# A change to a kernel

A Trainium2 kernel in raw Bass. Each change is traced through the code before it is run; then its result is given, and at the end why.

## The inputs

From the reference program:

~~~python
D_MODEL = 1024
BATCH = 1
SEQ = 512
DEPTH = 2
GRID_W = 64
CTX_LEN = 256
N_MIXERS = 3
CHUNK = 64
CONV_K = 3
Q_BLOCK = 128
ROPE_BASE = 10000.0
EPS = 1e-6
ADA_CHUNKS = 6
GDN_HEADS = 8
GDN_HEAD_K = 128
GDN_HEAD_V = 128
GDN_KW = GDN_HEADS * GDN_HEAD_K
GDN_VW = GDN_HEADS * GDN_HEAD_V
GDN_IN = 2 * GDN_KW + 2 * GDN_VW + 4 * GDN_HEADS
SSD_INNER = 2 * D_MODEL
SSD_HEAD_DIM = 64
SSD_HEADS = SSD_INNER // SSD_HEAD_DIM
SSD_GROUPS = 8
SSD_STATE = 128
SSD_GN = SSD_GROUPS * SSD_STATE
SSD_CONV_CH = SSD_INNER + 2 * SSD_GN
SSD_IN = SSD_INNER + SSD_CONV_CH + 2 * SSD_HEADS
MLA_HEADS = 16
MLA_NOPE = 64
MLA_ROPE = 32
MLA_V = 64
MLA_Q_RANK = 768
MLA_KV_RANK = 256
MLA_IN = MLA_Q_RANK + MLA_KV_RANK + MLA_ROPE
N_EXPERTS = 16
EXPERT_FF = 1024
EC_CAPACITY = 2
F32 = jnp.float32
FOX_HEADS = 8
FOX_HEAD_DIM = 64
FOX_WIDTH = FOX_HEADS * FOX_HEAD_DIM
POOL_WINDOWS = (2, 4, 8, 16)
POOL_GROUPS = len(POOL_WINDOWS)
POOL_WIDTH = D_MODEL - FOX_WIDTH
LRU_WIDTH = D_MODEL
def setup_inputs(seed=0):
    out = dict(first_inputs(seed))
    for name, value in second_inputs(seed + 1).items():
        if name != "x":
            out[name + "_2"] = value
    return out
def setup_inputs(seed=0):
    import zlib
    import numpy as np
    out = dict(_drawn_inputs(seed))
    spreads = {}
    factors = {'gdn_norm_g': 2.979,
     'ssd_conv_b': 3.357,
     'ssd_d': 3.058,
     'od_b_a_2': 58.953,
     'od_b_x_2': 25.003,
     'norm2_g': 2.932}
    for name, (base, spread) in spreads.items():
        noise = np.random.default_rng([zlib.crc32(name.encode()), seed]).standard_normal(out[name].shape)
        drawn = base * np.exp(spread * noise) if base else spread * noise
        out[name] = __import__('jax').numpy.asarray(drawn.astype(out[name].dtype))
    for name, factor in factors.items():
        out[name] = (out[name] * factor).astype(out[name].dtype)
    return out
~~~

## The kernel

This version passes the check below. Parts that the changes do not touch are left out, as marked.

~~~python
from contextlib import ExitStack, contextmanager
import numpy as np
import concourse.bass as bass
from concourse import mybir
F32 = mybir.dt.float32
U32 = mybir.dt.uint32
ALU = mybir.AluOpType
ACT = mybir.ActivationFunctionType
AX = mybir.AxisListType
P = 128
D = 1024
KT = D // P
HALF_K = KT // 2
NX, NC = 512, 256
T = NX + NC
TC, TX = NC // P, NX // P
TT = TC + TX
EPS = 1e-6
SLOT = 4096
GH, GK = 8, 128
SH, SP_, SG, SN = 32, 64, 8, 128
SR = SH // SG
SI = SH * SP_
# ... lines 24 to 26 left out
FH, FD = 8, 64
WINDOWS = (2, 4, 8, 16)
DFF = 2816
# ... lines 30 to 34 left out
ORDER = (tuple(range(TT)), tuple(reversed(range(TC))) + tuple(reversed(range(TC, TT))))
class Marks:
    def __init__(self, sem, *names):
        self.sem, self.names = sem, names
# ... lines 39 to 42 left out
class StepMarks:
    def __init__(self, sem, steps):
        self.sem, self.steps = sem, steps
# ... lines 46 to 48 left out
class Ring:
    def __init__(self, nc, ctx, slots):
        self.slots = slots
        self.buf = ctx.enter_context(nc.sbuf_tensor("weight_ring", [P, slots, SLOT], F32))
        self.extra = []
        self.arrived = [nc.alloc_semaphore(name=f"weights_arrived_{s}") for s in range(slots + MOST_EXTRA)]
        self.used = [nc.alloc_semaphore(name=f"weights_used_{s}") for s in range(slots + MOST_EXTRA)]
        self.loads, self.index, self.issued = [], {}, 0
        self.slot, self.before, self.times, self.turn = [], [], [], []
        self.last, self.count, self.turns, self.next = {}, {}, {}, 0
    def plan(self, name, source, slot=None):
        n = len(self.loads)
        if slot is None:
            slot = self.next
# ... lines 63 to 67 left out
        self.count[slot] = self.count.get(slot, 0) + len(self.loads[n])
# ... lines 69 to 77 left out
    def parts(self, n):
        slot, sources = self.slot[n], self.loads[n]
# ... lines 80 to 91 left out
    def wait(self, pe, name):
        n = self.index[name]
        pe.wait_ge(self.arrived[self.slot[n]], 16 * self.times[n])
    def claim(self, engine, name):
        n = self.index[name]
        engine.wait_ge(self.used[self.slot[n]], self.turn[self.before[n]])
    def done(self, engine, name):
        n = self.index[name]
        engine.wait_ge(self.used[self.slot[n]], self.turn[n])
    def used_up(self, name):
        return self.used[self.slot[self.index[name]]]
    def feed(self, sp, last):
        end = -1 if last is None else self.index[last]
# ... lines 105 to 111 stand in the diff
            for target, source in zip(self.parts(n) if self.loads[n] else (), self.loads[n]):
                sp.dma_start(target, source).then_inc(self.arrived[slot], 16)
            self.issued += 1
class Core:
    def __init__(self, nc, ctx, dram):
        self.nc, self.ctx, self.dram = nc, ctx, dram
        self.bank = [ctx.enter_context(nc.psum_tensor(f"bank{i}", [P, 512], F32)) for i in range(8)]
        self.stages, self.buffers, self.ended = 0, 0, []
    def sb(self, ctx, name, *shape):
        self.buffers += 1
        return ctx.enter_context(self.nc.sbuf_tensor(f"{name}_b{self.buffers}", [P, *shape], F32))
    @contextmanager
    def stage(self, *names):
        self.stages += 1
        sems = [self.nc.alloc_semaphore(name=f"{n}_s{self.stages}") for n in names]
# ... lines 127 to 140 left out
KEPT = 4
def place_constants(core):
    nc, ctx, dram = core.nc, core.ctx, core.dram
    core.ident = core.sb(ctx, "ident", P)
    core.ones = core.sb(ctx, "ones", P)
    core.tri = core.sb(ctx, "tri", 2, P)
    core.strict = core.sb(ctx, "strict", 2, P)
    core.level = core.sb(ctx, "level", len(LEVELS), P)
    core.iota = core.sb(ctx, "iota", 2 * CAPX)
    core.zero = core.sb(ctx, "zero", 1)
    core.eps = core.sb(ctx, "eps", 1)
    core.col0, at = {}, 0
    for name, _ in VECTORS:
        core.col0[name] = at
        at += int(np.prod(dram[name].shape)) // P
    core.cols = core.sb(ctx, "cols", at)
    width = {n: int(np.prod(dram[n].shape)) for n in HEADED}
    core.heads = core.sb(ctx, "heads", sum(width.values()))
    core.head, first = {}, 0
    for n in HEADED:
        core.head[n] = core.heads[:, first:first + width[n]]
        first += width[n]
    core.c2 = core.sb(ctx, "c2", KT, 2)
# ... lines 164 to 215 left out
def columns(core, name, index=0, count=KT):
# ... lines 217 to 220 left out
def ada_multiply(core, pe, bank, name, lane=0, first=True, last=True):
# ... lines 222 to 245 left out
class Renorm:
# ... lines 247 to 249 left out
    def __init__(self, core, own, sems, groups, X, ready, bank, junk, xn=None, hT=None, factor=None, shift=None, M=None,
                 gain=None, residual=True, scalar_rows=(0,), free=None):
        names = (self.POST if M else ()) + (self.PRE if hT else ())
        self.sem = dict(zip(names, sems))
        self.core, self.groups, self.X, self.M, self.gain, self.residual = core, groups, X, M, gain, residual
        self.ready, self.bank, self.junk, self.xn, self.hT = ready, bank, junk, xn, hT
        self.factor, self.shift, self.scalar_rows, self.free = factor, shift, scalar_rows, free
        n = sum(len(g) for g in groups)
        self.ss, self.rms, self.inv = (core.sb(own, x, n) for x in ("sum_squares", "rms", "inverse_rms"))
        if M:
            self.post_ss, self.post_rms, self.post_inv = (core.sb(own, x, n) for x in (
                "post_squares", "post_rms", "post_inverse"))
        self.junked = 0
# ... lines 263 to 272 left out
    def square(self, act, source, sums, n, sem):
        if self.junked:
            act.wait_ge(*self.junked)
        act.activation(self.junk, source, ACT.Square, accum_out=sums[:, n:n + 1]).then_inc(sem, 1)
# ... lines 277 to 351 left out
    def turn(self, pe, g, after=None):
# ... lines 353 to 391 left out
    def __init__(self, core, own, sems, groups, X, ready, bank, junk, M, gain, hT=None, factor=None):
        Renorm.__init__(self, core, own, (), groups, X, ready, bank, junk, hT=None, factor=factor, M=None, gain=gain)
        self.sem = dict(zip(self.POST + (self.PRE if hT else ()), sems))
        self.M, self.hT = M, hT
        n = sum(len(g) for g in groups)
        self.early_ss, self.post_ss, self.post_rms, self.post_inv = (core.sb(own, x, n) for x in (
            "early_squares", "post_squares", "post_rms", "post_inverse"))
        self.diagonal = core.sb(own, "inverse_diagonal", n, P) if hT else None
# ... lines 400 to 456 left out
    hT = core.sb(own, "hT", KT, T)
    groups = [[t, t + 1] for t in range(0, TT, 2)]
# ... lines 459 to 462 left out
        xn = core.sb(inner, "xn", TT, D)
        junk = core.sb(inner, "squares", D)
# ... lines 465 to 523 left out
def norm_rows(core, X, groups, sources, hT, factor, shift, xn, last_load, gain_source=None):
# ... lines 525 to 530 left out
        junk = core.sb(own, "squares", D)
# ... lines 532 to 585 left out
        junk = core.sb(own, "squares", 2, D)
# ... lines 587 to 673 left out
CONV_BANKS = 4
HALF_CV = CV // 2
class ConvTable:
    def __init__(self, units, sides):
        self.units, self.slots, self.place, self.made = units, [], {}, []
        firsts = products = combined = 0
        for u, (_, _, _, kind, _) in enumerate(units):
            parts = [("tile", 0, h) for h in range(2)] + [("tile", 1, h) for h in range(2)]
            if kind == "late":
                parts = [("late", side, 0) for side in range(2)]
            elif u:
                parts = [("product", x, 0) for x in CONV_ORDER]
            order = []
            second = 2 if len(parts) == 4 else 4
            for n, part in enumerate(parts):
                if n in (0, second) and 2 * u + (n > 0) < sides:
                    order.append(("side", 2 * u + (n > 0), 0))
                if n == 0 and sides and u == sides // 2:
                    order.append(("sides", 0, 0))
                order.append(part)
            for part in order:
                if part[0] not in ("side", "sides"):
                    products += 1
                self.place[u, part] = (len(self.slots), products)
                self.slots.append((u, part))
            self.made.append((firsts, combined))
            if self.seven(u):
                firsts += 1
                combined += len(CONV_MADE)
# ... lines 703 to 715 left out
        slot = self.place[u, part][0] - CONV_BANKS
        return self.slots[slot] if slot >= 0 else None
def conv_project(core, hT, units, taps, bias, last_load, token_blocks, S, side=(), complete=False, skip=None, chain=None, claim=None):
# ... lines 719 to 1189 left out
    def __init__(self, core, own, n, tokens, banks):
        self.core, self.n = core, n
        self.lane = 32 if n <= 32 else 64
        self.tiles = P // self.lane
        self.runs = [(i * (tokens // len(banks)), (i + 1) * (tokens // len(banks))) for i in range(len(banks))]
        self.banks = [core.bank[b] for b in banks]
        self.pad = core.sb(own, "narrow_weight", KT, self.lane)
        self.pick = core.sb(own, "narrow_pick", n)
        self.parts = core.sb(own, "narrow_parts", tokens)
# ... lines 1199 to 1228 left out
    def __init__(self, core, ctx, tag, heads):
        self.heads = heads
        self.step = core.sb(ctx, f"{tag}_step", TT, 2, heads)
        self.g = core.sb(ctx, f"{tag}_g", TT, 2, heads)
        self.cum = core.sb(ctx, f"{tag}_cum", TT, 2, heads)
        self.from_start = core.sb(ctx, f"{tag}_from_start", TT, 2, heads)
        self.to_end = core.sb(ctx, f"{tag}_to_end", TT, 2, heads)
        self.whole = core.sb(ctx, f"{tag}_whole", TT, 2, heads)
# ... lines 1237 to 1239 left out
    def __init__(self, core, own, load, H, bias, a_log, dec, with_beta):
        n = 2 * H
        self.core, self.load, self.H, self.n, self.bias, self.a_log, self.dec = core, load, H, n, bias, a_log, dec
        self.with_beta = with_beta
        self.first = n if with_beta else 0
        width = self.first + n
        self.narrow = Narrow(core, own, width, T, (6, 7))
        self.x, self.ax, self.ex = (core.sb(own, name, TT, n) for name in ("gate_x", "gate_abs", "gate_exp"))
        self.a = core.sb(own, "gate_a", n)
        self.acc = core.bank[4][:, 0:TT * width].rearrange("p (t n) -> p t n", n=width)
        self.sums = core.bank[6][:, 0:TT * n].rearrange("p (t d h) -> p t d h", d=2, h=H)
        self.wholes = core.bank[7][:, 0:TT * n].rearrange("p (t n) -> p t n", n=n)
    def begin(self, sems):
        (self.laid, self.multiplied, self.copied, self.turned, self.on_vector, self.on_scalar, self.summed) = sems
# ... lines 1254 to 1319 left out
GQ = 4
def delta_scan(core, qT, kT, V, O, dec, h0, last_load):
# ... lines 1322 to 1339 left out
    with ExitStack() as own, core.stage("pe_f", "pe_b", "dve_f", "dve_b", "act_f", "act_b", "pool_f", "pool_b",
# ... lines 1341 to 1354 left out
        UW = core.sb(own, "d_uv", 2, 2, GQ, TOP)
# ... lines 1356 to 1365 left out
        S = core.sb(own, "d_state", 2, GQ, P)
# ... lines 1367 to 1565 left out
        def _(act):
            for s in steps():
# ... lines 1568 to 1586 left out
                for d in (FWD, BWD):
                    if own_gram(d, s):
                        before = ORDER[d][s] - KEPT
                        wait(act, dvm[d], s, "ge")
                        for e in (FWD, BWD):
                            if before >= 0:
                                wait(act, dvm[e], ORDER[e].index(before), "ge")
# ... lines 1594 to 1617 left out
        def _(dve):
# ... lines 1619 to 1674 left out
            for s in steps():
# ... lines 1676 to 1690 left out
                for size in LEVELS[1:]:
                    for d in (FWD, BWD):
# ... lines 1693 to 1705 left out
                        else:
                            for r in range(2):
                                half = by_two(UW[:, d, 0])[:, :, r, :]
# ... lines 1709 to 1712 left out
                for d in (FWD, BWD):
# ... lines 1714 to 1720 left out
                    dve.tensor_tensor(S[:, d], S[:, d], wide(dec.whole, d, t), ALU.mult).then_inc(dvm[d].sem, 1)
                    wait(dve, pem[d], s, "state")
                    wait(dve, dvm[d], s, "fade")
                    dve.tensor_tensor(S[:, d], S[:, d], B[d][3], ALU.add).then_inc(dvm[d].sem, 1)
# ... lines 1725 to 1729 left out
BLOCK_PLACE = {1: (0, 0), 2: (1, 0), 6: (1, 1), 5: (2, 0), 7: (2, 1), 3: (3, 0), 4: (3, 1)}
def block_sums(core, own):
    return core.sb(own, "weight_block_sums", 4, HALF_K, 256)
def as_block_sums(x):
    return x.rearrange("p a b -> p (a b)")[:, 0:4 * HALF_K * 256].rearrange("p (i k n) -> p i k n", i=4, n=256)
def begin_plain(core, pe, src, name, tile, side, count):
    core.ring.wait(pe, name)
# ... lines 1737 to 1743 stand in the diff
    ring = core.ring
    HN = 256
    loads = [(j, r, load, n // 2, sum(m for _, m in group[:r])) for j, group in enumerate(groups)
             for r, (load, n) in enumerate(group)]
    units = [(i, p) for i in range(len(loads)) for p in range(pairs)]
    u0 = len(units) - pairs
# ... lines 1750 to 1756 stand in the diff
            engine.wait_ge(moved, 2 * (u0 + g) + q + 1)
        def rows_ready_early(engine, u):
# ... lines 1759 to 1762 left out
        steps = tail.steps(core, own, tail_sems, row_groups, rows_ready, tail_bank) if tail else None
# ... lines 1764 to 1767 left out
        if heads:
            heads.begin(own, tail_sems, [[tiles[p], tiles[p + pairs]] for _, p in units], [loads[i][0] for i, _ in units],
                        moved, combined)
        def tokens(i):
            _, _, _, h, at = loads[i]
            a, b = slice(0, half), slice(half, 2 * half)
            return src[:, at:at + h, a], src[:, at + h:at + 2 * h, a], src[:, at:at + h, b], src[:, at + h:at + 2 * h, b]
# ... lines 1775 to 1781 stand in the diff
            return [w[:, a:a + h, n:n + HN] for a in (0, h) for n in (0, HN)]
        def pair_bank(u, i):
# ... lines 1784 to 1861 left out
        def evacuate(engine, u, links):
# ... lines 1863 to 1869 left out
            for side, tile in enumerate((p, p + pairs)):
# ... lines 1871 to 1875 left out
                evac(engine, linked, j, r, tiles[tile], part).then_inc(moved, 1)
# ... lines 1877 to 1937 left out
        def _(dve):
# ... lines 1939 to 1948 left out
            def add_third(i):
# ... lines 1950 to 1952 left out
                dve.tensor_tensor(sums(i)[2], A11, A21, ALU.subtract).then_inc(token_sums, 1)
# ... lines 1954 to 1966 left out
            def combine(u):
# ... lines 1968 to 1984 left out
                if units[u][1] == pairs - 1:
                    dve.sem_inc(ring.used_up(loads[units[u][0]][2]), 1)
# ... lines 1987 to 2045 left out
class JoinTail:
    def __init__(self, core, own, X, M, gain_source, hT=None, factor=None, out=None, following=None):
        self.following = following
        self.core, self.X, self.M, self.gain_source, self.hT = core, X, M, gain_source, hT
        self.factor, self.out = factor, out
        self.gain = core.sb(own, "gain_row", D)
        self.junk = core.sb(own, "squares", D)
# ... lines 2053 to 2056 left out
        hT = self.hT
# ... lines 2058 to 2060 left out
    def begin_next(self, pe, steps, c):
        if c == 0:
            steps.wait_moved(pe, 0)
            self.core.ring.wait(pe, self.following)
# ... lines 2065 to 2079 left out
class RouteTail:
    def __init__(self, core, X, source, first, xn, hT, junk, keep=False):
        self.core, self.X, self.source, self.first, self.xn, self.hT, self.junk = core, X, source, first, xn, hT, junk
        self.keep = keep
# ... lines 2084 to 2087 left out
    def steps(self, core, own, sems, groups, ready, bank):
        self.rows_loaded, self.normed_stored, *self.rows_stored = sems[:5]
        self.groups = groups
        def free(engine, g, q):
            if self.in_place(g):
                engine.wait_ge(self.rows_stored[g], 32)
        return Renorm(core, own, sems[5:], groups, self.row, ready, bank, self.junk,
# ... lines 2095 to 2109 left out
    def store_normed(self, sp, steps, g):
        for q, n, t in steps.rows(g):
            steps.wait_scaled(sp, g, q)
            sp.dma_start(self.core.h_dram[t * P:(t + 1) * P, :], steps.xn(g, q, t)).then_inc(self.normed_stored, 16)
# ... lines 2114 to 2120 left out
    def end(self, sp, groups):
# ... lines 2122 to 2125 left out
class Heads:
    NAMES = ("gate_spread", "gate_copied", "head_squared", "head_mean", "head_rooted", "head_inverse", "gated",
             "gated_turned", "turned_on_scalar", "turned_on_vector")
    def __init__(self, core, own, y, yT, gate, streams, first):
        self.core, self.y, self.yT, self.gate, self.streams, self.first = core, y, yT, gate, streams, first
        self.z = core.sb(own, "z_part", 4, 512)
        self.following = None
        self.evacuated = 0
# ... lines 2134 to 2136 left out
        self.tiles, self.cols, self.moved, self.combined = tiles, cols, moved, combined
# ... lines 2138 to 2154 left out
    def evacuate(self, act, linked, j, r, t, part):
# ... lines 2156 to 2177 left out
class DeltaHeads(Heads):
    def __init__(self, core, own, y, yT, gate):
        super().__init__(core, own, y, yT, gate, 2, 0)
        self.ss = core.sb(own, "head_sums", TT * GH)
        self.rms = core.sb(own, "head_rms", TT * GH)
        self.inv = core.sb(own, "head_inverse", TT * GH)
        self.junk = core.sb(own, "head_squares", GK)
    def start_scalar(self, act, part):
        count = TT * GH // 2
# ... lines 2187 to 2192 left out
    def on_scalar(self, act, v):
# ... lines 2194 to 2196 left out
    def on_vector(self, dve, v):
        if v == 0:
# ... lines 2199 to 2201 left out
            dve.reciprocal(self.inv[:], self.rms[:]).then_inc(self.inverse, 1)
# ... lines 2203 to 2223 left out
                    .then_inc(self.turned_on_vector, 1)
    def end_scalar(self, act):
        pass
# ... lines 2227 to 2238 stand in the diff
        j = self.cols[v]
        for q, n, t in self.rows(v):
            act.wait_ge(self.gated, n + 1)
# ... lines 2242 to 2271 left out
    def end_vector(self, dve):
# ... lines 2273 to 2275 left out
        dve.tensor_scalar(self.rms[:], self.rms[:], 1.0 / SI, EPS, ALU.mult, ALU.add).then_inc(self.mean, 1)
        dve.wait_ge(self.rooted, 1)
        dve.reciprocal(self.inv, self.rms[:]).then_inc(self.inverse, 1)
def add_scaled(X, gate, inv, tmp):
    def evac(dve, linked, j, r, t, part):
# ... lines 2281 to 2285 left out
def add_gated(X, gate, tmp, width=512):
    def evac(dve, linked, j, r, t, bank):
# ... lines 2288 to 2292 left out
def add_parts(M):
    def evac(dve, linked, j, r, t, part):
# ... lines 2295 to 2299 left out
def swiglu_up(core, hT, hid, T, loads, last_load, following):
    HK, HN = KT // 2, NX // 2
    PRODUCTS = 7
    units = []
    for g, u, f0, tiles in loads:
        for name, part in ((g, "gate"), (u, "up")):
            units += [(name, part, f0 + c, c, c + 2 == tiles) for c in range(0, tiles, 2)]
    with ExitStack() as own, core.stage("plain", "token_sums", "weight_sums", "product", "combined", "activated", "stored",
# ... lines 2308 to 2310 left out
        S = core.sb(own, "swiglu_sums", 2, 4, HK, P)
# ... lines 2312 to 2377 left out
        def _(dve):
# ... lines 2379 to 2389 left out
            def combine(u):
                name, part, f, _, last_of_load = units[u]
                at = C[:, u % 2]
                if part == "gate":
                    before = [n for n in range(u - 1) if units[n][1] == "gate" and n % 2 == u % 2]
                    if before:
                        dve.wait_ge(activated, sum(units[n][1] == "gate" for n in range(before[-1] + 1)))
                else:
                    before = [n for n in range(u - 1) if units[n][1] == "gate" and n % 2 == u % 2]
                    if before:
                        dve.wait_ge(activated, sum(units[n][1] == "gate" for n in range(before[-1] + 1)))
# ... lines 2401 to 2425 left out
            dve.tensor_tensor(T[:, 0], B12, B11, ALU.subtract).then_inc(token_sums, 1)
            dve.tensor_tensor(T[:, 2], B22, B12, ALU.subtract).then_inc(token_sums, 1)
            dve.wait_ge(token_sums, 1)
            dve.tensor_tensor(T[:, 1], B22, T[:, 0], ALU.subtract).then_inc(token_sums, 1)
            dve.wait_ge(token_sums, 3)
            dve.tensor_tensor(T[:, 3], B21, T[:, 1], ALU.subtract).then_inc(token_sums, 1)
# ... lines 2432 to 2440 left out
    def __init__(self, parts):
        self.jobs, self.at, self.pooled_at, self.scaled_at = list(self.START), {}, {}, {}
        last = self.GROUPS - 1
        for p in range(last):
            for n, load in enumerate(("ev_k", "ev_q", "ev_u")):
                self.add(p * parts + 2 * n, load, p if load == "ev_u" else p + 1)
            self.pooled_at[(p + 1) * parts - 1] = p
            if p:
                self.add_mix(p * parts + 6, p - 1, (p + 1) * parts)
        self.add(last * parts, "ev_u", last)
        self.pooled_at[last * parts + 3] = last
        self.add_mix(last * parts + 4, last - 1, last * parts + 6)
        self.add_mix(last * parts + 7, last, None)
# ... lines 2454 to 2466 left out
    pairs, parts, lead, groups = FH // 2, NX // FD, WINDOWS[-1], len(WINDOWS)
# ... lines 2468 to 2484 left out
        inv = core.sb(own, "inverse_count", groups, lead)
# ... lines 2486 to 2492 left out
        heads = (slice(0, FD), slice(FD, P))
# ... lines 2494 to 2735 left out
    tiles = LD // P
# ... lines 2737 to 2882 left out
def route(core, hT, sets, layer, rows, row_parts, gates, gate, last_load, slot_tokens=None):
    nt = sum(len(tiles) for tiles, _, _, _ in sets)
    used = sum(cap for _, cap, _, _ in sets)
    groups = used // GROUP
    with ExitStack() as own, core.stage("summed", "dve_done", "exped", "turned", "link", "back", "laid",
# ... lines 2888 to 2995 left out
        def _(act):
            act.wait_ge(link, 2)
            act.activation(ex[:], ex[:], ACT.Exp).then_inc(exped, 1)
            for n in range(2 * len(sets)):
                act.wait_ge(gate_spread, n + 1)
# ... lines 3001 to 3006 stand in the diff
def expert_load(core, layer, expert, part):
    n = int(part[-1])
    if part[:-1] == "down":
# ... lines 3010 to 3019 left out
def moe(core, layer, parts, rows, row_parts, gates, gate, last_load, slot_tokens=None, X=None):
    ring = core.ring
    slots = sum(cap for _, _, cap in parts)
    groups = slots // GROUP
# ... lines 3024 to 3026 left out
    with ExitStack() as own, core.stage("fetched_even", "fetched_odd", "tokens_turned", "tokens_moved", "activated",
# ... lines 3028 to 3033 left out
        xs = core.sb(own, "xs", 2, KT, slots)
        sl = core.sb(own, "moe_silu", groups, COLS)
        hid = core.sb(own, "moe_hid", groups, COLS)
        hT = core.sb(own, "moe_hidT", groups, COLS // P, P)
# ... lines 3038 to 3059 left out
        def _(pool):
            def fetch(e):
                pool.indirect_dma_start(got[0:slots, e % 2, :], None, core.h_dram,
                                        bass.IndirectOffsetOnAxis(rows[0:slots, e:e + 1], 0)).then_inc(fetched[e % 2], 16)
# ... lines 3064 to 3275 left out
HG = SG // 2
def ssd_scan(core, BT, CT, XS, Y, dec, g0, last_load):
    TE_SLOTS = BK_SLOTS = JOB_SLOTS = 2
    with ExitStack() as own, core.stage(
# ... lines 3280 to 3295 left out
        H = core.sb(own, "s_state", 2, HG, SR, SP_)
# ... lines 3297 to 3347 left out
        def _(pe):
# ... lines 3349 to 3355 left out
            def multiply(j):
# ... lines 3357 to 3360 left out
                pe.matmul(cb_bank, BT[:, g, cols], CT[:, g, late(t)], start=True, stop=True).then_inc(cb_done, 1)
# ... lines 3362 to 3372 left out
            def read_state(u):
                pe.wait_ge(state, u - HG + 1)
# ... lines 3375 to 3447 left out
        def _(pool):
# ... lines 3449 to 3463 left out
            def fade_state(u):
                pool.wait_ge(state, u - HG + 1)
# ... lines 3466 to 3479 left out
        def _(dve):
# ... lines 3481 to 3505 left out
            def add_state(u):
# ... lines 3507 to 3511 left out
                else:
                    dve.wait_ge(fade, 2 * (u - HG) + 2)
# ... lines 3514 to 3534 left out
def plan(core):
    ring, dram = core.ring, core.dram
    def columns_of(name, w, count, first=0, width=512):
# ... lines 3538 to 3540 left out
    def row_groups(name, w, step):
        for j in range(w.shape[1] // 512):
            for n, r in enumerate(range(0, w.shape[0], step)):
                ring.plan(f"{name}{j}_{n}", by_k(w, j * 512, (j + 1) * 512, r, min(r + step, w.shape[0])))
    def experts(layer):
        ring.plan(f"router{layer}", by_k(dram["router_w"][layer], 0, NE))
# ... lines 3547 to 3553 stand in the diff
            ring.plan("final_gain", dram["final_norm_g"].partition_broadcast(P), slot=ring.slots + EXPERT_SLOTS[layer] - 3)
    def swiglu(layer):
        for j in range(-(-DFF // 512)):
# ... lines 3557 to 3565 left out
        for layer, j in SIDE_TILES[half][tiles]:
            ring.plan(f"ada{layer}_{j}", by_k(dram["ada_w"][layer], j * 512, (j + 1) * 512), slot=2)
    for half in range(2):
        for n, (part, tiles) in enumerate((("q", slice(0, 1)), ("k", slice(1, 5)), ("v", slice(5, None)))):
            ring.plan(f"gdn_{part}{half}", by_k(w, n * gdn + half * 512, n * gdn + half * 512 + 512),
                      slot=(n + half) % 2)
# ... lines 3572 to 3578 left out
    for half in range(2):
        ring.plan(f"ssd_lent{half}", (), slot=2)
        firsts = [SI + half * (SI // 2) + j * 512 for j in range(2)] + [2 * SI + half * 512, 2 * SI + sn + half * 512]
        for j, (part, first) in enumerate(zip((f"x{half}_0", f"x{half}_1", f"b{half}", f"c{half}"), firsts)):
# ... lines 3583 to 3602 left out
    for j, before in ((0, "od_in0"), (1, "od_ax")):
        ring.plan(f"od_out{j}", by_k(w, j * 512, (j + 1) * 512), slot=ring.slot[ring.index[before]])
    ring.next = ring.slot[ring.index["od_in1"]]
# ... lines 3606 to 3611 left out
def first_norm(core, own, source, last_load):
    hT = core.sb(own, "hT", KT, T)
    groups = [[t, t + 1] for t in range(0, TT, 2)]
    with ExitStack() as inner:
        X = core.sb(inner, "X", TT, D)
        xn = core.sb(inner, "xn", TT, D)
# ... lines 3618 to 3625 left out
def gdn_layer(core, kept):
    O = kept.rearrange("p (t h c) -> p t h c", t=TT, h=GH)
    with ExitStack() as own:
        hT = opening(core, own, kept.rearrange("p (t n) -> p t n", t=TT), f"ada0_{ADA_FIRST - 1}")
        with ExitStack() as scans:
# ... lines 3631 to 3634 left out
            for half in range(2):
                h0 = half * GQ
                with ExitStack() as scan:
# ... lines 3638 to 3645 left out
                    with ExitStack() as sums:
                        lent = core.sb(sums, "conv_token_sums", T * KT)[:] if half else kept
                        blocks = lent.rearrange("p (i k n) -> p i k n", i=4, k=HALF_K)
                        S = core.sb(sums, "conv_weight_sums", 4, HALF_K, P)
# ... lines 3650 to 3656 left out
        gate = core.sb(own, "gate", 2, D)
# ... lines 3658 to 3662 left out
        X = core.sb(own, "X", TT, D)
        tmp = core.sb(own, "gated", 512)
        rest = hT[:].rearrange("p k n -> p (k n)")[:, 4 * HALF_K * 256:].rearrange("p (q n) -> p q n", n=D)
        tail = RouteTail(core, X, lambda t: input_rows(core, t), 0, lambda g, q, t: rest[:, q, :],
                         kept.rearrange("p (k n) -> p k n", k=KT), core.sb(own, "squares", D)[:])
        gemm_seven(core, oT[:], [[(f"gdn_out{j}", KT)] for j in range(2)], range(TT),
                   add_gated(lambda t: X[:, t, :], gate, tmp), "gdn_out1", as_block_sums(hT[:]), tail=tail, begun=(2, 0))
# ... lines 3670 to 3675 stand in the diff
            chain = ("ssd_dt", SH, core.head["ssd_dt_bias"], core.head["ssd_a_log"], dec, False)
# ... lines 3677 to 3686 stand in the diff
                        units += [(f"ssd_{part}{half}", c, SI // P + n * SG + half * HG + c, kind,
                                   [target[:, x, :] for x in (c, c + 1)]) for c in range(0, HG, 2)]
                    mine = Y[:, :, half * (SH // 2):(half + 1) * (SH // 2), :]
# ... lines 3690 to 3696 left out
                    with ExitStack() as sums:
# ... lines 3698 to 3700 left out
                        if half:
                            S = core.sb(sums, "conv_weight_sums", 4, HALF_K, P)[:]
                        else:
                            S = kept.rearrange("p (i m) -> p i m", i=TX)[:, :, SI // 2:SI // 2 + HALF_K * P] \
                                .rearrange("p i (k c) -> p i k c", c=P)
                        conv_project(core, hT, units,
# ... lines 3707 to 3709 left out
                                     claim=f"ssd_lent{half}")
                    ssd_scan(core, BT, CT, XS, mine, dec, half * HG, f"ssd_c{half}")
        inv = core.sb(own, "ssd_inverse", TX)
# ... lines 3713 to 3731 stand in the diff
    nt = len(tiles)
    sets = [(list(range(TC, TT)), CAPX, 0, NC)]
    parts = [(0, 0, CAPX)]
    if nt == TT:
        sets.insert(0, (list(range(TC)), CAPC, CAPX, 0))
        parts.append((1, CAPX, CAPC))
    with ExitStack() as own:
        more = core.sb(own, "weight_ring_extra", EXPERT_SLOTS[layer] - len(lent), SLOT)
        core.ring.extra = [more[:, n, :] for n in range(EXPERT_SLOTS[layer] - len(lent))] + list(lent)
        rows = own.enter_context(core.nc.sbuf_tensor(f"slot_rows_{layer}", [P, NE], U32))
        groups = sum(cap for _, cap, _, _ in sets) // GROUP
        row_parts = own.enter_context(core.nc.sbuf_tensor(f"slot_row_parts_{layer}", [P, groups, NE], U32))
        gates = core.sb(own, "slot_gates", groups, NE)
        gate = core.sb(own, "gate", len(sets), D)
        slot_tokens = core.sb(own, "slot_tokens", groups, NE) if X is not None else None
        route(core, hT, sets, layer, rows, row_parts, gates, gate, f"router{layer}" if X is None else "normed_rows",
              slot_tokens)
        moe(core, layer, parts, rows, row_parts, gates, gate, f"moe{layer}_{NE - 1}_down1", slot_tokens, X)
        core.ring.extra = []
def copy_parts(M):
    return lambda dve, linked, j, r, t, part: dve.tensor_copy(M[:, t, j * 512:(j + 1) * 512], part)
def swiglu_layer(core, X, M, hT, layer, following):
    with ExitStack() as own:
        hid = core.sb(own, "hidden", DFF // P, NX)
        n = -(-DFF // 512)
        loads = [(f"ffn{layer}_gate{j}", f"ffn{layer}_up{j}", 4 * j, min(4, DFF // P - 4 * j)) for j in range(n)]
        T = M[:].rearrange("p t n -> p (t n)").rearrange("p (i k n) -> p i k n", i=4, n=NX // 2)
        swiglu_up(core, hT, hid, T, loads, f"ffn{layer}_up{n - 1}", (f"ffn{layer}_down0_0", 0, 0, 4))
        steps = -(-DFF // D)
        groups = [[(f"ffn{layer}_down{j}_{r}", min(KT, DFF // P - r * KT)) for r in range(steps)] for j in range(2)]
        tail = JoinTail(core, own, X, M, core.dram["ffn_post_g_2"][layer], **following)
        gemm_seven(core, hid[:], groups, range(TX),
                   add_parts(M), f"ffn{layer}_down1_{steps - 1}", as_block_sums(hT[:]), tail=tail,
                   begun=(4, 0))
def even_layer(core, X, M, hT, catT, following, late):
    with ExitStack() as own:
        with ExitStack() as inner:
            QT = core.sb(inner, "qT", 4, NX)
            KTt = core.sb(inner, "kT", 4, NX)
            U = core.sb(inner, "u", 2, WINDOWS[-1] + NX)
            V = core.sb(inner, "v", TX, FH * FD)
            even_mix(core, hT, QT, KTt, U, V, catT[:, 4:8, :], catT[:, 0:4, :], "ev_u", late)
        tail = JoinTail(core, own, X, M, core.dram["mix_post_g_2"][0], **following)
        gemm_seven(core, catT[:], [[(f"ev_out{j}", KT)] for j in range(2)], range(TX), copy_parts(M), "ev_out1",
                   as_block_sums(hT[:]), tail=tail)
def odd_layer(core, X, M, hT, following):
    with ExitStack() as own:
        gate = core.sb(own, "lru_gate", KT, NX)
        raw = core.sb(own, "lru_raw", KT, 3 + NX)
        xr = core.sb(own, "lru_x", KT, NX)
        y = core.sb(own, "lru_y", KT, NX)
        odd_mix(core, hT, raw, xr, gate, y, "od_in1")
        tail = JoinTail(core, own, X, M, core.dram["mix_post_g_2"][1], **following)
        gemm_seven(core, y[:], [[(f"od_out{j}", KT)] for j in range(2)], range(TX), copy_parts(M), "od_out1",
                   as_block_sums(hT[:]), tail=tail, begun=(5, 5))
def second_start(core, X, M, hT, catT):
    def normed_by(name, layer, following):
        return {"hT": hT, "factor": columns(core, name, layer), "following": following}
    later = catT[:, 0:4, :].rearrange("p k n -> p (k n)")
    gain = later[:, 0:D]
    inv = later[:, D:D + 8].rearrange("p (g i q) -> p g i q", g=2, i=2)
    norm_twice(core, X, M, hT, columns(core, "mix_pre_g_2", 0), f"moe1_{NE - 1}_down1",
               gain, inv)
    def norm_rows_late(dve, linked):
        for t in range(TX):
            linked(dve.scalar_tensor_tensor(out=X[:, t, :], in0=X[:, t, :],
                                            scalar=inv[:, t // 2, 0, t % 2:t % 2 + 1], in1=gain,
                                            op0=ALU.mult, op1=ALU.mult))
    even_layer(core, X, M, hT, catT, normed_by("ffn_pre_g_2", 0, "ffn0_gate0"), norm_rows_late)
    return normed_by
def second_rest(core, X, M, hT, normed_by, out):
    swiglu_layer(core, X, M, hT, 0, normed_by("mix_pre_g_2", 1, "od_in2"))
    odd_layer(core, X, M, hT, normed_by("ffn_pre_g_2", 1, "ffn1_gate0"))
    swiglu_layer(core, X, M, hT, 1, {"out": token_major(out[0])})
def program(nc, dram, out):
    with ExitStack() as ctx:
        core = Core(nc, ctx, dram)
        core.ring = Ring(nc, ctx, 3)
        core.x_dram = nc.dram_tensor("residual", (T, D), F32, kind="Internal").ap()
        core.row_dram = nc.dram_tensor("decay_rows", ((TT - TC) * 2 * SH, P), F32, kind="Internal").ap()
        core.h_dram = nc.dram_tensor("normed", (T, D), F32, kind="Internal").ap()
# ... lines 3813 to 3815 left out
        with ExitStack() as first_layer:
# ... lines 3817 to 3819 left out
            with ExitStack() as conditioning:
                core.c32 = core.sb(conditioning, "c_padded", KT * GROUP + GROUP)
                core.ada_pick = core.sb(conditioning, "ada_pick", 2 * SIDES)
                kept = core.sb(conditioning, "heads_out", TT * D)
                core.input_loaded = [nc.alloc_semaphore(name=f"input_rows_loaded_{g}") for g in range(TT // 2)]
                constants(core, kept[:].rearrange("p (t n) -> p t n", t=TT))
                gdn_layer(core, kept[:])
                moe_layer(core, 0, list(range(TT)), kept[:].rearrange("p (k n) -> p k n", k=KT))
        core.mod, core.factor = second
        with ExitStack() as second_layer:
            kept = core.sb(second_layer, "heads_out", TX * SI)
            ssd_layer(core, kept[:])
            X, M = (kept[:, n * TX * D:(n + 1) * TX * D].rearrange("p (t n) -> p t n", t=TX) for n in range(2))
            hT = core.sb(second_layer, "hT", KT, NX)
            with ExitStack() as even:
                catT = core.sb(even, "mixedT", KT, NX)
                moe_layer(core, 1, list(range(TC, TT)), kept[:, TX * D:].rearrange("p (k n) -> p k n", k=KT),
                          [x[:].rearrange("p k n -> p (k n)") for x in (catT, hT)] + [kept[:, TX * D:TX * D + SLOT]], X)
                normed_by = second_start(core, X, M, hT, catT)
            second_rest(core, X, M, hT, normed_by, out)
        core.clear_ended()
INPUTS = ["x", "c", "ctx", "c_ctx", "ada_w", "ada_b", "norm1_g", "norm2_g", "router_w",
          "moe_in", "moe_down", "columns", "headed", "gdn_w_in", "gdn_conv_w", "gdn_a_log", "gdn_dt_bias", "gdn_norm_g",
          "gdn_w_out", "ssd_w_in", "ssd_conv_w", "ssd_conv_b", "ssd_a_log", "ssd_dt_bias", "ssd_d",
          "ssd_norm_g", "ssd_w_out", "final_norm_g", "mix_pre_g_2", "mix_post_g_2", "ffn_pre_g_2",
          "ffn_post_g_2", "ffn_w_gate_2", "ffn_w_up_2", "ffn_w_down_2", "ev_w_in_2", "ev_b_f_2",
# ... lines 3846 to 3848 left out
    gate, up, down = (np.asarray(inputs[f"moe_w_{x}"]) for x in ("gate", "up", "down"))
# ... lines 3850 to 3854 left out
    heads = [np.asarray(inputs[n]).reshape(-1) for n in HEADED]
    return {"columns": np.concatenate(flat).T, "headed": np.concatenate(heads), "moe_in": pairs.reshape(layers, NE, TILES, P, 2 * QUARTER_K, FF), "moe_down": halves}
def kernel(**inputs):
# ... lines 3858 to 3862 left out
    for name in INPUTS:
        a = np.ascontiguousarray(inputs[name])
        arrays[f"in_{name}"] = a
        dram[name] = nc.dram_tensor(f"in_{name}", a.shape, F32, kind="ExternalInput").ap()
# ... lines 3867 to 3870 left out
~~~

## The check

Each version is built for the chip and then run in the instruction-level simulator with its race detector on. The run must end, and the outputs must be finite and agree with the reference within bounds. A version can fail by a data race, a semaphore race, a deadlock, NaN or inf, wrong values, a read of memory that it has not written, or a refusal by the build. The simulator fills memory that was never written with NaN and refuses most reads of bytes that still belong to an earlier tile.

## Change 1, to the kernel above

~~~diff
--- before.py
+++ after.py
@@ -105,7 +105,7 @@
         while self.issued < len(self.loads):
             n = self.issued
             before, slot = self.before[n], self.slot[n]
-            if (before is not None and before > end) or slot - self.slots >= len(self.extra):
+            if (before is not None and before > end) or (self.loads[n] and slot - self.slots >= len(self.extra)):
                 break
             if before is not None:
                 sp.wait_ge(self.used[slot], self.turn[before])
@@ -1737,7 +1737,7 @@
     w = core.ring.view(name)
     for k in range(count):
         pe.matmul(core.bank[side][:], src[:, k, tile * P:(tile + 1) * P], w[:, k, :], start=(k == 0), stop=False)
-def gemm_seven(core, src, groups, tiles, evac, last_load, T, on_scalar=False, tail=None, heads=None, begun=(0, 0)):
+def gemm_seven(core, src, groups, tiles, evac, last_load, T, on_scalar=False, tail=None, heads=None, begun=(0, 0), S=None):
     nt = len(tiles)
     pairs = nt // 2
     half = pairs * P
@@ -1750,7 +1750,9 @@
     with ExitStack() as own, core.stage("token_sums", "weight_sums", "plain", "product", "combined", "first_copied",
                                         "moved", "link", *(tail.names() if tail else ()), *(heads.NAMES if heads else ())) as (
             block, token_sums, weight_sums, plain, product, combined, first_copied, moved, link, *tail_sems):
-        S = core.sb(own, "token_block_sums", 3, src.shape[1] // 2, half)
+        if S is None:
+            sums_of_tokens = core.sb(own, "token_block_sums", 3, src.shape[1] // 2, half)
+            S = [sums_of_tokens[:, n] for n in range(3)]
         C = core.sb(own, "product_parts", 2 if on_scalar else 1, 7, HN)
         first = core.sb(own, "first_product", 2, 1, HN)
         def rows_ready(engine, g, q):
@@ -1775,7 +1777,7 @@
         def sums(i):
             _, _, _, h, at = loads[i]
             k = slice(at // 2, at // 2 + h)
-            return S[:, 0, k], S[:, 1, k], tokens(i)[2], S[:, 2, k]
+            return S[0][:, k], S[1][:, k], tokens(i)[2], S[2][:, k]
         def weights(i):
             _, _, load, h, _ = loads[i]
             w = ring.view(load)
@@ -2227,12 +2229,12 @@
     def end_vector(self, dve):
         pass
 class BlockHeads(Heads):
-    def __init__(self, core, own, kept, y, yT, gate):
+    def __init__(self, core, own, kept, y, yT, gate, junk):
         super().__init__(core, own, y, yT, gate, 1, TC)
         self.parts = core.sb(own, "row_squares", TX, SI // 512)
         self.rms = core.sb(own, "row_rms", TX)
         self.inv = kept
-        self.junk = core.sb(own, "row_junk", 512)
+        self.junk = junk
     def start_scalar(self, act, part):
         pass
     def on_scalar(self, act, v):
@@ -3001,6 +3003,7 @@
                 act.activation(gate[:, n // 2, (n % 2) * 512:(n % 2 + 1) * 512], core.bank[6 + n % 2][:], ACT.Copy) \
                     .then_inc(gate_copied, 1)
 EXPERT_SLOTS = (5, 6)
+AHEAD = ((), (3, 4))
 QUARTER_K = KT // 4
 COLS = D // TILES
 EXPERT_PARTS = ("in0", "in1", "in2", "in3", "down0", "down1")
@@ -3547,7 +3550,8 @@
         if layer:
             ring.plan("normed_rows", (), slot=ring.slots + EXPERT_SLOTS[layer] - 1)
         slots = [(ring.next + n) % ring.slots for n in range(ring.slots)]
-        slots += [ring.slots + n for n in range(EXPERT_SLOTS[layer])]
+        extra = [ring.slots + n for n in range(EXPERT_SLOTS[layer])]
+        slots = [extra[n] for n in AHEAD[layer]] + slots + [x for n, x in enumerate(extra) if n not in AHEAD[layer]]
         for n, (e, part) in enumerate(expert_order()):
             ring.plan(f"moe{layer}_{e}_{part}", expert_load(core, layer, e, part), slot=slots[n % len(slots)])
         if layer:
@@ -3670,6 +3674,8 @@
 def ssd_layer(core, kept):
     Y = kept.rearrange("p (t h c) -> p t h c", t=TX, h=SH)
     with ExitStack() as own:
+        room = core.sb(own, "room_of_mixed_rows", 2, SLOT)
+        inside = room[:].rearrange("p a b -> p (a b)")
         hT = first_norm(core, own, lambda t: core.x_dram[t * P:(t + 1) * P, :], f"moe0_{NE - 1}_down1")
         with ExitStack() as scans:
             dec = Decays(core, scans, "ssd", SH)
@@ -3677,10 +3683,10 @@
             taps, tiles = core.col0["ssd_conv_w"], (SI + 2 * SG * SN) // P
             for half in range(2):
                 with ExitStack() as scan:
-                    XS = core.sb(scan, "ssd_xs", TT, SH // 2, SP_)
+                    xs = inside[:, 0:TT * SI // 2].rearrange("p (t n) -> p t n", t=TT)
+                    XS = xs.rearrange("p t (h c) -> p t h c", c=SP_)
                     BT = core.sb(scan, "ssd_bT", HG, CV)
-                    CT = core.sb(scan, "ssd_cT", HG, NX)
-                    xs = XS[:].rearrange("p t h c -> p t (h c)")
+                    CT = inside[:, TT * SI // 2:].rearrange("p (g n) -> p g n", g=HG)
                     units = [(f"ssd_x{half}_{c // 4}", c % 4, half * 8 + c, "turn",
                               [xs[:, :, x * P:(x + 1) * P] for x in (c, c + 1)]) for c in range(0, 8, 2)]
                     for n, (part, kind, target) in enumerate((("b", "plain", BT), ("c", "late", CT))):
@@ -3713,19 +3719,29 @@
         gate = core.sb(own, "gate", 1, D)
         yT = core.sb(own, "ssd_yT", SI // P, NX)
         with ExitStack() as sums:
-            heads = BlockHeads(core, sums, inv[:], kept.rearrange("p (t n) -> p t n", t=TX), yT[:], gate[:])
+            part = HALF_K * NX // 2
+            S = [room[:, 1, n * part:(n + 1) * part].rearrange("p (k n) -> p k n", k=HALF_K) for n in range(3)]
+            heads = BlockHeads(core, sums, inv[:], kept.rearrange("p (t n) -> p t n", t=TX), yT[:], gate[:],
+                               room[:, 1, 3 * part:3 * part + 512])
             heads.following = ("ssd_out0_0", 0, 0, 7)
             gemm_seven(core, hT[:, :, NC:], [[(f"ssd_z{j}", KT)] for j in range(SI // 512)], range(TC, TT),
-                       heads.evacuate, "ssd_z3", block_sums(core, sums), on_scalar=True, heads=heads)
+                       heads.evacuate, "ssd_z3", room[:, 0].rearrange("p (i k n) -> p i k n", i=4, k=HALF_K),
+                       on_scalar=True, heads=heads, S=S)
         X = kept[:, 0:TX * D].rearrange("p (t n) -> p t n", t=TX)
+        core.ring.extra = [None] * AHEAD[1][0] + [room[:, 1], room[:, 0]]
         tmp = core.sb(own, "gated", 512)
         groups = [[(f"ssd_out{j}_{n}", KT) for n in range(SI // D)] for j in range(2)]
-        xn = core.sb(own, "xn", TX, D)
-        squares = hT[:].rearrange("p k n -> p (k n)")[:, 4 * HALF_K * 256:4 * HALF_K * 256 + D]
+        free = hT[:].rearrange("p k n -> p (k n)")
+        later = kept[:, TX * D:]
+        xn = free[:, 0:TX * D].rearrange("p (t n) -> p t n", t=TX)
+        part = KT * (NX // 2)
+        S = [x.rearrange("p (k n) -> p k n", k=KT) for x in (later[:, 0:part], later[:, part:2 * part],
+                                                             free[:, TX * D:TX * D + part])]
+        squares = core.sb(own, "squares", D)[:]
         tail = RouteTail(core, X, lambda t: core.x_dram[t * P:(t + 1) * P, :], TC, lambda g, q, t: xn[:, t - TC, :],
                          kept[:, TX * D:].rearrange("p (k n) -> p k n", k=KT), squares, keep=True)
         gemm_seven(core, yT[:], groups, range(TC, TT), add_scaled(lambda t: X[:, t - TC, :], gate, inv, tmp), "ssd_out1_1",
-                   as_block_sums(hT[:]), tail=tail, begun=(7, 0))
+                   as_block_sums(hT[:]), tail=tail, begun=(7, 0), S=S)
 def token_major(x):
     return x.rearrange("(t p) n -> p t n", p=P)
 def moe_layer(core, layer, tiles, hT, lent=(), X=None):
~~~

### Trace

1. The diff, hunk by hunk.
 - `feed`: the extra-slot break now applies only to loads with sources.
 - `gemm_seven`: new `S=None`; token sums become a list of three APs; `sums` indexes the list.
 - `BlockHeads`: `junk` is passed in.
 - `AHEAD = ((), (3, 4))`; the layer 1 expert slot order starts with extras 3 and 4.
 - `ssd_layer`: `room` [2, 4096] is allocated first; XS and CT become views of it.
 - z gemm: T in `room[:, 0]`, S and junk in `room[:, 1]`.
 - out gemm: `ring.extra` names room halves; `xn` moves to hT columns 0:4096, S to the upper half of `kept` and hT 4096:6144; squares gets its own buffer.

2. Shapes of the scan views. XS takes TT*SI//2 = 6*1024 = 6144 columns; CT takes HG*NX = 4*512 = 2048, so the total is 8192 = 2*SLOT. XS splits 1024 into 16 heads of 64, and `xs[:, :, x*P:(x+1)*P]` for x up to 7 stays inside. The two are disjoint. Half 1 reuses the same bytes as half 0, as the exit and re-entry of `scan` did with the same shapes. Layout and bounds close.

3. The z gemm. `src.shape[1]//2` = 4, half = 2*128 = 256, so each S part is 1024 columns, and `part` = 4*512//2 = 1024. S takes 0:3072 of `room[:, 1]` and junk 3072:3584, below 4096. T takes 4*4*256 = 4096 of `room[:, 0]`. XS and CT lie in the same bytes, but their last readers are in the `ssd_scan` stage, and this stage writes S and T before PE reads them. All operands are SBUF float32. `sums` writes and reads through the same helper.

4. The out gemm's S. Here `src.shape[1]` is SI//P = 16, so S needs 8 by 256 = 2048 columns per part; `part` = KT*256 = 2048. `later` has 4096 columns for two parts, and `free[:, 4096:6144]` ends exactly at hT's 8*768 = 6144. Does the upper `kept` still hold head rows that are needed? The heads' stage turns them into yT, and the new sums belong to the following stage. Does the tail's destination, also `kept[:, TX*D:]`, overwrite S while PE reads it? Its writes copy what PE has turned; TensorE matmuls complete in program order according to the Trainium skill's TensorE page, so turns placed after the last products protect the older reads. The old squares place would collide with S[2]; squares has moved out. This closes as far as the lines print, with the PE ordering itself in omitted lines.

5. `xn` over T. `as_block_sums(hT[:])` is also columns 0:4096. Group 0 holds tiles 0 and 2, so its `xn` rows cover 0:1024 and 2048:3072, which are T[0] and T[2]. There are two pairs, and `u0 = len(units) - pairs`. Group 0 rows are ready at `moved` 2*u0+1 and 2*u0+2, when unit u0+1 may still read T for pair 1. Can `xn` be written before those products end? `moved` alone would permit it. Scaling, however, also needs the inverse rms, after squares and root; DVE supplies reciprocals in the norm code that is printed for the heads. If the DVE queue places group 0's reciprocal after `combine(u0+1)`, which must consume the last products, the wait chain covers T's readers. Whether the queue is laid out so is in omitted lines (1987 to 2045 and the Renorm body). No printed line orders it the wrong way. This remains the risk, not a finding.

6. `feed` and the early loads. The out gemm sets extra = [None, None, None, room[:, 1], room[:, 0]]. After ssd_out1_1 the plan has router1 in a ring slot, `normed_rows` with no sources in slot 8, then moe1. `normed_rows` now passes although 8-3 = 5 is not below 5, and it issues no DMA. moe1 n=0 goes to slot 6, index 3, room[:, 1]; n=1 to slot 7, index 4, room[:, 0]. Their predecessors are moe0 loads, whose used counts are waited on. Room's z gemm reads lie in the preceding stage.

7. Could feed reach a None entry? n=2, 3 and 4 take ring slots next, next+1 and next+2; n=5 takes slot 3, index 0, which is None. With three ring slots and the router on the one before `next`, n=4's slot is the router's. Its `before` is router1, which is greater than `end` = ssd_out1_1, so feed breaks at n=4. None is never touched, given that an explicit slot leaves `next` alone; the code's explicit `ring.next = ...` assignment fits that.

8. Do the early bytes match later views? `room` is the first buffer in `own` after `kept`. When `own` closes, `hT` [8, 512] takes 4096 columns there and `catT` the next 4096. In `moe_layer`, EXPERT_SLOTS[1] - 3 = 3 `more` slots, then catT at index 3 and hT at index 4. So room[:, 1] = catT and room[:, 0] = hT under stack allocation. The crossed order in the diff matches. No printed write to either comes between, and `arrived` orders PE after the DMA.

9. Later use of the slots. The period is nine: 6, 7, three ring slots, 3, 4, 5, 8. With 96 loads the last slot 6 use is n=90, and final_gain at slot 3+6-3 = 6 follows it through `before`. Slot 8's first expert is n=8, after `normed_rows`, which guards the turned rows in upper `kept`. Layer 0 has an empty AHEAD, so its order is unchanged.

10. Space. In the z gemm 32 KiB of room replaces 16+12+2 KiB. In the out gemm room and 4 KiB of squares replace 16+24 KiB. In the scan 32 KiB replaces XS and CT. First norm gains room: ring 48, kept 32, room 32, hT 24, X 24, xn 24, squares 4, together 188 KiB, plus constants whose sizes are partly left out; about 208 KiB is usable per the Trainium skill's SBUF page. It fits unless the constants exceed 20 KiB, and the printed ones are small.

11. Weighing. Slots, extents and aliases agree in every count. The riskiest new access is the group 0 `xn` write over T during unit u0+1. The expected closing order is DVE's `combine(u0+1)` before group 0's inverse; it is not printed. A data race is the leading alternative. The forecast is a pass with moderate confidence.

Verdict before the run: it passes the check (chance of passing: 62 in 100).

### Result

The version read memory that it had not written, or went out of bounds.

~~~text
RuntimeError: Attempt to read data for sbuf tensor mixedT_b207 (id: 216) accessed memory that's potentially conflicting with
  - room_of_mixed_rows_b141 (line 122, 
~~~

## Trying a fix

The cut message names the reader, `mixedT_b207` (`catT`), and the tensor that still holds the bytes, `room_of_mixed_rows_b141`. `core.ring.extra = [None] * AHEAD[1][0] + [room[:, 1], room[:, 0]]` lets `feed` load moe1 n=0 and n=1 through `room`. After `ssd_layer` returns, `moe_layer` lends `catT` and `hT` for extras 3 and 4, so the likely refused read is that of n=0. Equal addresses, as in step 8, do not make them one tensor. The `hT` half has the same slip. A repair must write and read each load through one tensor. Replacing only the lent list would leave `final_gain`, slot 6, arriving through `room` while `gain` comes from `catT`. Hence both names become views of `room`; the two allocations still reserve its bytes.

~~~diff
--- before.py
+++ after.py
@@ -3743,4 +3743,5 @@
         gemm_seven(core, yT[:], groups, range(TC, TT), add_scaled(lambda t: X[:, t - TC, :], gate, inv, tmp), "ssd_out1_1",
                    as_block_sums(hT[:]), tail=tail, begun=(7, 0), S=S)
+    return room
 def token_major(x):
     return x.rearrange("(t p) n -> p t n", p=P)
@@ -3845,9 +3846,11 @@
         with ExitStack() as second_layer:
             kept = core.sb(second_layer, "heads_out", TX * SI)
-            ssd_layer(core, kept[:])
+            room = ssd_layer(core, kept[:])
             X, M = (kept[:, n * TX * D:(n + 1) * TX * D].rearrange("p (t n) -> p t n", t=TX) for n in range(2))
-            hT = core.sb(second_layer, "hT", KT, NX)
+            core.sb(second_layer, "hT", KT, NX)
+            hT = room[:, 0].rearrange("p (k n) -> p k n", k=KT)
             with ExitStack() as even:
-                catT = core.sb(even, "mixedT", KT, NX)
+                core.sb(even, "mixedT", KT, NX)
+                catT = room[:, 1].rearrange("p (k n) -> p k n", k=KT)
                 moe_layer(core, 1, list(range(TC, TT)), kept[:, TX * D:].rearrange("p (k n) -> p k n", k=KT),
                           [x[:].rearrange("p k n -> p (k n)") for x in (catT, hT)] + [kept[:, TX * D:TX * D + SLOT]], X)
~~~

Loads, gain, normed rows and mixed rows in these 8192 columns now keep one tensor from the scan to the last reader, and no space is added. The views rely on the stack giving `hT` and `mixedT` the first and second half of `room`, and on its handle staying usable after `own` closes. A refusal of that handle, or the hidden group 0 `xn` race over T, are the main risks. A pass is somewhat more likely than not. Chance of passing: 66 in 100.

The patched version passed the check.

The pass shows, in the simulator, that the handle stays usable after `own` closes and that the views cause no conflict that the check reports. The addresses themselves are not printed. The patch was not run on a chip. It only quiets the check if addresses coincide, since the same DMAs and reads then use the same bytes. It gives up no overlap, but leaves `room` outliving its scope, with two allocations that no code uses guarding its bytes. Allocating `room` in `second_layer` would mend that, but it would keep the `catT` half reserved through `second_rest`.

## Why change 1 failed

The rule comes from the check's text: most reads of bytes that still belong to an earlier tile are refused. Equal addresses do not hand data from one tensor to the next. Before the change, `lent` reached `feed` inside `moe_layer`, after `catT` and `hT` existed, so each lent load was written and read under one name.

If offsets coincide exactly, as the allocation order suggests, a chip would find the weights there, so only the checker objects. Not run on a chip.

The trace in hindsight. Step 8 found the very place but asked the wrong question: "Do the early bytes match later views?" It settled on addresses and on `arrived`, which orders PE after the DMA, and never tested the bytes' owner. The printed code shows the change of owner: `room` is entered on `own` in `ssd_layer`, while `hT` and `catT` are entered afterwards in `program`.

Step 5's suspicion, `xn` over T, was ranked as the riskiest access. The patched version leaves `xn = free[:, 0:TX * D]` and T in `as_block_sums(hT[:])` as they were and passes with the race detector on. Step 11's ranking therefore put the weight on the wrong access. Its "Slots, extents and aliases agree in every count" repeats step 8's error: the aliases agree in address, not in owner.

To carry over. When a change prefetches into a buffer that is freed before the data is used, check that the consumer reads through the same allocation as the writer; in this simulator a new tensor at the same address does not own the old tensor's bytes until they are written through it.
